# A change to a kernel

A Trainium2 kernel in raw Bass for eight cores. Each change is traced through the code before it is run; then its result is given, and at the end why.

## The inputs

From the reference program:

~~~python
D_MODEL = 1024
BATCH = 2
SEQ = 16384
DEPTH = 1
DEC_BATCH = 32
DEC_SEQ = 32
PAST_LEN = 2048
D_MIX = D_MODEL
W_A = D_MIX // 2
W_B = D_MIX - W_A
CONV_W = 3
HIST_C = CONV_W - 1
POOL_WINDOWS = (2, 4, 8, 16)
N_GROUPS_B = len(POOL_WINDOWS)
GC = W_B // N_GROUPS_B
HIST_P = max(POOL_WINDOWS) - 1
PLE_DIM = 256
PROJ_W = 4 * W_A + 2 * W_B
EPS = 1e-6
def setup_inputs(seed: int = 0) -> dict:
    key = jax.random.key(seed)
    ks = jax.random.split(key, 20)
    f32 = jnp.float32
    nrm = lambda k, shape, s: jax.random.normal(k, shape, f32) * s
    return {
        "x_prompt": nrm(ks[0], (BATCH, SEQ, D_MODEL), 1.0),
        "x_sample": nrm(ks[1], (DEC_BATCH, DEC_SEQ, D_MODEL), 1.0),
        "cache_conv": nrm(ks[2], (DEPTH, DEC_BATCH, HIST_C, W_A), 1.0),
        "cache_pool": nrm(ks[3], (DEPTH, DEC_BATCH, HIST_P, W_B), 1.0),
        "p_prompt": nrm(ks[4], (DEPTH, BATCH, SEQ, PLE_DIM), 1.0),
        "p_sample": nrm(ks[5], (DEPTH, DEC_BATCH, DEC_SEQ, PLE_DIM), 1.0),
        "g_mix": 1.0 + nrm(ks[6], (DEPTH, D_MODEL), 0.05),
        "w_in": nrm(ks[7], (DEPTH, D_MODEL, PROJ_W), D_MODEL ** -0.5),
        "conv_w": nrm(ks[8], (DEPTH, CONV_W, W_A), CONV_W ** -0.5),
        "conv_b": nrm(ks[9], (DEPTH, W_A), 0.02),
        "pool_w": nrm(ks[10], (DEPTH, N_GROUPS_B, GC, GC), GC ** -0.5),
        "pool_scale": 1.0 + nrm(ks[11], (DEPTH, W_B), 0.1),
        "w_out": nrm(ks[12], (DEPTH, D_MIX, D_MODEL), D_MIX ** -0.5),
        "g_ple": 1.0 + nrm(ks[13], (DEPTH, D_MODEL), 0.05),
        "w_ple_gate": nrm(ks[14], (DEPTH, D_MODEL, D_MODEL), D_MODEL ** -0.5),
        "w_ple": nrm(ks[15], (DEPTH, PLE_DIM, D_MODEL), PLE_DIM ** -0.5),
        "g_final": 1.0 + nrm(ks[16], (D_MODEL,), 0.05),
    }
~~~

## The kernel

This version passes the check below. Parts that the changes do not touch are left out, as marked.

~~~python
import numpy as np
from contextlib import ExitStack
import concourse.bass as bass
import concourse.mybir as mybir
from concourse.bass_utils import run_bass_kernel_spmd
F32 = mybir.dt.float32
BF16 = mybir.dt.bfloat16
AF = mybir.ActivationFunctionType
ALU = mybir.AluOpType
D = 1024
PW = 3072
PLE = 256
EPS = 1e-6
HALO = 16
NCORES = 8
def build(NPS):
    NT = NPS + 1
    NPTOK = NPS * 512
    NQ = 4 * NPS + 1
    NXB = 9
    nc = bass.Bass("TRN2", target_bir_lowering=False)
    def din(name, shape):
        return nc.dram_tensor(name, shape, F32, kind="ExternalInput").ap()
    def dout(name, shape):
        return nc.dram_tensor(name, shape, F32, kind="ExternalOutput").ap()
    xp = din("xp", [HALO + NPTOK, D])
    pp = din("pp", [NPTOK, PLE])
    xs = din("xs", [128, D])
    ps_in = din("ps", [128, PLE])
    cconvT = din("cconvT", [128, 4, 4, 2])
    cpoolT = din("cpoolT", [128, 4, 4, 15])
    w_in = din("w_in", [24, 128, D])
    w_out = din("w_out", [D, D])
    w_gate = din("w_gate", [D, D])
    w_ple = din("w_ple", [PLE, D])
    pool_w = din("pool_w", [4, 128, 128])
    prm_in = din("prm", [128, 36])
    gfin_in = din("gfin", [128, D])
    icnt_in = din("icnt", [128, 4, 16])
    ident_in = nc.dram_tensor("ident", [128, 128], BF16, kind="ExternalInput").ap()
    yp = dout("yp", [NPTOK, D])
    ys = dout("ys", [128, D])
    sconv_p = dout("sconv_p", [128, 4, 2])
    spool_p = dout("spool_p", [128, 4, 15])
    sconv_s = dout("sconv_s", [128, 4, 4, 2])
    spool_s = dout("spool_s", [128, 4, 4, 15])
    es = ExitStack()
    with es:
        def sb(name, shape, dt):
            return es.enter_context(nc.sbuf_tensor(name, shape, dt))
        def psum(name, shape, dt):
            return es.enter_context(nc.psum_tensor(name, shape, dt))
        def sem(name):
            return es.enter_context(nc.semaphore(name))
        xh = sb("xh", [128, NXB, D], F32)
        pin = sb("pin", [128, 4, PLE], F32)
        winb = sb("winb", [128, 8, PW], BF16)
        woutb = sb("woutb", [128, 8, D], BF16)
        wgb = sb("wgb", [128, 8, D], BF16)
        wpb = sb("wpb", [128, 2, D], BF16)
        pwb = sb("pwb", [128, 4, 128], BF16)
        prm = sb("prm_sb", [128, 36], F32)
        gfin = sb("gfin_sb", [128, D], F32)
        icnt = sb("icnt_sb", [128, 4, 16], F32)
        idb = sb("idb", [128, 128], BF16)
        nh = sb("nh", [128, 1], F32)
        hn = [sb(f"hn{i}", [128, D], BF16) for i in range(3)]
        pb = [sb(f"pb{i}", [128, PLE], BF16) for i in range(2)]
        hnT = [sb(f"hnT{i}", [128, 8, 512], BF16) for i in range(2)]
        hnTh = sb("hnTh", [128, 8, HALO], BF16)
        yT = [sb(f"yT{i}", [128, 8, 512], BF16) for i in range(2)]
        hn2T = [sb(f"hn2T{i}", [128, 8, 128], BF16) for i in range(2)]
        pT = [sb(f"pT{i}", [128, 2, 128], BF16) for i in range(3)]
        th = sb("th0", [128, D], F32)
        UP = [sb(f"UP{c}", [128, 1, 2 + 512], F32) for c in range(4)]
        VP = [sb(f"VP{g}", [128, 1, 16 + 512], F32) for g in range(4)]
        US = [UP[c][:, 0, 0:4 * 34].rearrange("p (s t) -> p s t", s=4) for c in range(4)]
        VS = [VP[g][:, 0, 0:4 * 48].rearrange("p (s t) -> p s t", s=4) for g in range(4)]
        tA2 = sb("tA2", [128, 512], F32)
        tA3 = sb("tA3", [128, 512], F32)
        tB1 = sb("tB1", [128, 512], F32)
        sA = sb("sA", [128, 16 + 512], F32)
        sB = sb("sB", [128, 16 + 512], F32)
        tB3 = sb("tB3", [128, 512], BF16)
        t16 = sb("t16", [128, 16], F32)
        t16h = sb("t16h", [128, 16], F32)
        st1 = sb("st1", [128, NQ], F32)
        st2 = sb("st2", [128, NQ], F32)
        st3 = sb("st3", [128, NQ], F32)
        sth = sb("sth", [128, 1], F32)
        TR = psum("TR", [128, 1024], BF16)
        NF, NTB = 4, 3
        FB = [psum(f"FB{i}", [128, 512], F32) for i in range(NF)]
        TB = [psum(f"TB{i}", [128, 512], F32) for i in range(NTB)]
        d_x = [sem(f"d_x{i}") for i in range(NXB)]
        d_p = [sem(f"d_p{i}") for i in range(4)]
        d_y = [sem(f"d_y{i}") for i in range(NXB)]
        d_stg = [sem(f"d_stg{i}") for i in range(4)]
        d_misc, d_halo, d_cache = sem("d_misc"), sem("d_halo"), sem("d_cache")
        d_statep, d_states = sem("d_statep"), sem("d_states")
        pe_a, pe_b, pe_m = sem("pe_projA"), sem("pe_projB"), sem("pe_poolmm")
        pe_hA, pe_hB = sem("pe_haloA"), sem("pe_haloB")
        pe_th, pe_tn, pe_tp, pe_to = sem("pe_trhalo"), sem("pe_trN"), sem("pe_trP"), sem("pe_trO")
        pe_w, pe_g, pe_p = sem("pe_wout"), sem("pe_gate"), sem("pe_ple")
        a_hsq, a_hhn, a_hh, a_hv = sem("a_halosq"), sem("a_halohn"), sem("a_haloh"), sem("a_halov")
        a_u, a_z, a_c, a_v, a_zb = sem("a_u"), sem("a_siluA"), sem("a_conv0"), sem("a_v"), sem("a_siluB")
        a_sq1, a_hn1, a_sq2, a_hn2 = sem("a_sq1"), sem("a_hn1"), sem("a_sq2"), sem("a_hn2")
        a_sq3, a_pb, a_th = sem("a_sq3"), sem("a_pb"), sem("a_tanh")
        v_hst, v_hT, v_hu = sem("v_halost"), sem("v_haloT"), sem("v_halou")
        v_u, v_c1, v_c2, v_y = sem("v_u"), sem("v_conv1"), sem("v_conv2"), sem("v_bconv")
        v_s, v_t16, v_pl, v_m = sem("v_sum"), sem("v_t16"), sem("v_pooled"), sem("v_mixB")
        v_s1, v_s2, v_s3 = sem("v_st1"), sem("v_st2"), sem("v_st3")
        v_nT, v_pT, v_oT = sem("v_hnT"), sem("v_pT"), sem("v_hn2T")
        v_add, v_gp, v_fin = sem("v_add"), sem("v_gateple"), sem("v_fin")
        g_nh, g_hpw = sem("g_nh"), sem("g_halopow")
        g_ya, g_uh, g_vh, g_s = sem("g_ya"), sem("g_uhist"), sem("g_vhist"), sem("g_sum")
        g_p1, g_p2, g_p3, g_add = sem("g_pow1"), sem("g_pow2"), sem("g_pow3"), sem("g_add")
        s_stg = [sem(f"s_stg{i}") for i in range(4)]
        N_MISC = 4
        def nsub(i):
            return 4 if i < NPS else 1
        def ntok(i):
            return 512 if i < NPS else 128
        gmix_b = prm[:, 0:8].unsqueeze(2).to_broadcast([128, 8, 128])
        def cw(jj, c):
            col = 16 + jj * 4 + c
            return prm[:, col:col + 1]
        def cbias(c):
            return prm[:, 28 + c:29 + c]
        def pscale(g):
            return prm[:, 32 + g:33 + g]
# ... lines 132 to 138 left out
        for gi in range(8):
# ... lines 140 to 145 left out
        STG_USES = [len([s for s in range(len(stages)) if s % 4 == v]) for v in range(4)]
        def stage_src(w):
            kind, k = w
            if kind == "in":
                return w_in[k].rearrange("p (k n) -> p k n", k=8)
            if kind == "out":
                return w_out[k * 128:(k + 1) * 128, :]
            if kind == "gate":
                return w_gate[k * 128:(k + 1) * 128, :]
            if kind == "ple":
                return w_ple[k * 128:(k + 1) * 128, :]
            return pool_w.rearrange("g c d -> c g d")
        def stage_view(w):
            v = stg_views[stage_no[w] % 4]
            if w[0] == "in":
                return v.rearrange("p (k n) -> p k n", k=8)
            if w[0] == "pool":
                return v[:, 0:512].rearrange("p (g n) -> p g n", g=4)
            return v
        def wait_landed(e, w):
            s = stage_no[w]
            e.wait_ge(d_stg[s % 4], 16 * (s // 4 + 1))
        def wait_converted(e, w):
            s = stage_no[w]
            e.wait_ge(s_stg[s % 4], s // 4 + 1)
        def consumed(w):
            return s_stg[stage_no[w] % 4]
# ... lines 173 to 175 left out
        for i in range(NT):
            for gi in range(8):
                c = gi // 2
                if gi % 2 == 0:
# ... lines 180 to 183 left out
                    if gi > 0:
                        fb_uses += [(v_m, 4 * i + c)]
                else:
                    if i == 0:
                        fb_uses += [(a_hv, c + 1)]
# ... lines 189 to 197 left out
                    if 0 <= gi - 2 < 4:
                        s.append(("tr", 4 * (i - 1) + gi - 2))
                    if gi < 4:
                        s.append(("wout", 4 * (i - 1) + gi))
                steps.append(s)
            return steps
        N_TR = {1: 0, 5: 1, 6: 2, 7: 3}
        N_NORM = {0: 0, 4: 1, 5: 2, 6: 3}
        last_q = NQ - 1
        tb_uses = []
        tr_uses = [(v_hT, 1)] + [(v_nT, j + 1) for j in range(4)]
        for i in range(NT + 1):
            todo = o_steps(i) if i < NT else [[("wout", last_q), ("tr", last_q), ("gate", last_q)]]
            for gi, s in enumerate(todo):
                for what, q in s:
                    if what == "wout":
                        tb_uses += [(v_add, 2 * q + 1), (v_add, 2 * q + 2)]
                        tr_uses += [(v_pT, q + 1)]
                    elif what == "gate":
                        tb_uses += [(a_th, 2 * q + 1), (a_th, 2 * q + 2), (v_gp, 2 * q + 1), (v_gp, 2 * q + 2)]
                    else:
                        tr_uses += [(v_oT, q + 1)]
                if i + 1 < NT and gi in N_TR and N_TR[gi] < nsub(i + 1):
                    tr_uses += [(v_nT, 4 * (i + 1) + N_TR[gi] + 1)]
        hn_uses = [("halo", 0)] + [("N", j) for j in range(4)]
        for i in range(NT):
            for gi in range(8):
                if i >= 1 and gi < 4:
                    hn_uses.append(("O", 4 * (i - 1) + gi))
                if i + 1 < NT and gi in N_NORM and N_NORM[gi] < nsub(i + 1):
                    hn_uses.append(("N", 4 * (i + 1) + N_NORM[gi]))
        hn_uses.append(("O", last_q))
        hn_at = {u: n for n, u in enumerate(hn_uses)}
        def hn_buf(u):
            return hn[hn_at[u] % 3]
        def wait_hn_free(e, u):
            n = hn_at[u] - 3
            if n >= 0:
                kind, q = hn_uses[n]
                if kind == "halo":
                    e.wait_ge(pe_th, 1)
                elif kind == "N":
                    e.wait_ge(pe_tn, q + 1)
                else:
                    e.wait_ge(pe_to, q + 1)
        def U_of(i, c):
            return UP[c] if i < NPS else US[c]
        def V_of(i, g):
            return VP[g] if i < NPS else VS[g]
        def dims(i):
            return (1, 512) if i < NPS else (4, 32)
        def v3(ap, i):
            return ap.rearrange("p (s t) -> p s t", s=dims(i)[0])
        def sv(buf, i):
            S_, T_ = dims(i)
            return buf[:, 0:S_ * (16 + T_)].rearrange("p (s t) -> p s t", s=S_)
        def sums(i, g):
            S_, T_ = dims(i)
            V, a3, b3 = V_of(i, g), sv(sA, i), sv(sB, i)
            W = 2 ** (g + 1)
            lo = 16 - (W - 2)
            steps = [(a3[:, :, lo:16 + T_], V[:, :, lo:16 + T_], V[:, :, lo - 1:15 + T_])]
            src, dst, sh = a3, b3, 2
            while 2 * sh <= W:
                lo = 16 - (W - 2 * sh)
                steps.append((dst[:, :, lo:16 + T_], src[:, :, lo:16 + T_], src[:, :, lo - sh:16 + T_ - sh]))
                src, dst, sh = dst, src, 2 * sh
            return steps, src
        fb_bank = {}
        n = 0
        for i in range(NT):
            for gi in range(8):
                c = gi // 2
                names = []
                if gi % 2 == 0:
# ... lines 273 to 275 left out
                    if gi > 0:
                        names += [("M", i, c - 1, 0)]
                else:
                    if i == 0:
                        names += [("hB", c, 0)]
# ... lines 281 to 288 left out
        for i in range(NT + 1):
            for s in o_steps(i) if i < NT else [[("wout", last_q), ("gate", last_q)]]:
                for what, q in s:
                    for name in {"wout": ["wout"], "gate": ["gate", "ple"], "tr": []}[what]:
                        tb_bank[(name, q)] = (TB[n % NTB], TB[(n + 1) % NTB])
                        n += 2
        def tensor_program(e):
            pos = {"fb": 0, "tb": 0, "tr": 0}
            def take_fb():
                n = pos["fb"]
                pos["fb"] += 1
                if n >= NF:
                    e.wait_ge(*fb_uses[n - NF])
                return FB[n % NF]
            def take_tb():
                n = pos["tb"]
                pos["tb"] += 1
                if n >= NTB:
                    e.wait_ge(*tb_uses[n - NTB])
                return TB[n % NTB]
            def take_tr():
                n = pos["tr"]
                pos["tr"] += 1
                if n >= 1:
                    e.wait_ge(*tr_uses[n - 1])
            def proj(ch, src, n, done):
                bank = take_fb()
                for k in range(8):
                    mm = e.matmul(bank[:, 0:n], lhsT=winb[:, k, ch * 128:(ch + 1) * 128], rhs=src[:, k, 0:n],
                                  start=(k == 0), stop=(k == 7))
                mm.then_inc(done, 1)
            def transposes(src, nch, rows, done):
                take_tr()
                for k in range(nch):
                    t = e.transpose(out=TR[:, k * 128:k * 128 + rows], in_=src[0:rows, k * 128:(k + 1) * 128],
                                    identity=idb[0:rows, 0:rows])
                t.then_inc(done, 1)
            def n_transposes(i, j):
                q = 4 * i + j
                e.wait_ge(a_hn1, q + 1)
                transposes(hn_buf(("N", q)), 8, 128, pe_tn)
            def pool_mm(i, g):
                n = ntok(i)
                e.wait_ge(v_pl, 4 * i + g + 1)
                bank = take_fb()
                if i == 0 and g == 0:
                    wait_converted(e, ("pool", 0))
                e.matmul(bank[:, 0:n], lhsT=pwb[:, g, :], rhs=tB3[:, 0:n], start=True, stop=True).then_inc(pe_m, 1)
            def o_wout(q):
                i, j = q // 4, q % 4
                e.wait_ge(g_ya, 4 * i + 4)
                e.wait_ge(v_m, 4 * i + 4)
                if q == 0:
                    wait_converted(e, ("out", 4))
                    wait_converted(e, ("out", 5))
                    wait_converted(e, ("out", 6))
                    wait_converted(e, ("out", 7))
                b0 = take_tb()
                b1 = take_tb()
                for k in range(8):
                    for hf, b in ((0, b0), (1, b1)):
                        mm = e.matmul(b[:, :], lhsT=yT[i % 2][:, k, j * 128:(j + 1) * 128],
                                      rhs=woutb[:, k, hf * 512:(hf + 1) * 512], start=(k == 0), stop=(k == 7))
                        if k == 7:
                            mm.then_inc(pe_w, 1)
                e.wait_ge(a_pb, q + 1)
                transposes(pb[q % 2], 2, 128, pe_tp)
            def o_tr(q):
                e.wait_ge(a_hn2, q + 1)
                transposes(hn_buf(("O", q)), 8, 128, pe_to)
            def o_gate(q):
                e.wait_ge(v_oT, q + 1)
                if q == 0:
                    wait_converted(e, ("gate", 4))
                    wait_converted(e, ("gate", 5))
                    wait_converted(e, ("gate", 6))
                    wait_converted(e, ("gate", 7))
                    wait_converted(e, ("ple", 0))
                    wait_converted(e, ("ple", 1))
                b0 = take_tb()
                b1 = take_tb()
                for k in range(8):
                    for hf, b in ((0, b0), (1, b1)):
                        mm = e.matmul(b[:, :], lhsT=hn2T[q % 2][:, k, :], rhs=wgb[:, k, hf * 512:(hf + 1) * 512],
                                      start=(k == 0), stop=(k == 7))
                        if k == 7:
                            mm.then_inc(pe_g, 1)
                e.wait_ge(v_pT, q + 1)
                b0 = take_tb()
                b1 = take_tb()
                for k in range(2):
                    for hf, b in ((0, b0), (1, b1)):
                        mm = e.matmul(b[:, :], lhsT=pT[q % 3][:, k, :], rhs=wpb[:, k, hf * 512:(hf + 1) * 512],
                                      start=(k == 0), stop=(k == 1))
                        if k == 1:
                            mm.then_inc(pe_p, 1)
            e.wait_ge(d_misc, 16 * N_MISC)
            e.wait_ge(a_hhn, 1)
            transposes(hn_buf(("halo", 0)), 8, HALO, pe_th)
            for j in range(4):
                n_transposes(0, j)
            for i in range(NT):
                n = ntok(i)
                src = hnT[i % 2]
                steps = o_steps(i)
                e.wait_ge(v_nT, 4 * i + nsub(i))
                for gi in range(8):
                    c = gi // 2
                    if i == 0:
                        for cc in groups[gi]:
                            wait_converted(e, ("in", cc))
                    if gi % 2 == 0:
                        if i == 0:
                            proj(c, hnTh, HALO, pe_hA)
                            proj(8 + c, hnTh, HALO, pe_hA)
                        proj(c, src, n, pe_a)
                        proj(8 + c, src, n, pe_a)
                        proj(12 + c, src, n, pe_a)
                        proj(4 + c, src, n, pe_a)
                        if gi > 0:
                            pool_mm(i, c - 1)
                    else:
                        if i == 0:
                            proj(16 + c, hnTh, HALO, pe_hB)
                        proj(16 + c, src, n, pe_b)
                        proj(20 + c, src, n, pe_b)
                    for what, q in steps[gi]:
                        if what == "gate":
                            o_gate(q)
                        elif what == "tr":
                            o_tr(q)
                        else:
                            o_wout(q)
                    if i + 1 < NT and gi in N_TR and N_TR[gi] < nsub(i + 1):
                        n_transposes(i + 1, N_TR[gi])
                pool_mm(i, 3)
            o_wout(last_q)
            o_tr(last_q)
            o_gate(last_q)
        def scalar_program(e):
            def square1(q):
                e.wait_ge(d_x[q % NXB], 16 * (q // NXB + 1))
                wait_hn_free(e, ("N", q))
                e.activation(out=hn_buf(("N", q))[:, :], in_=xh[:, q % NXB, :], func=AF.Square,
                             accum_out=st1[:, q:q + 1]).then_inc(a_sq1, 1)
            def scale1(q):
                e.wait_ge(g_p1, q + 1)
                e.activation(out=hn_buf(("N", q))[:, :], in_=xh[:, q % NXB, :], func=AF.Copy,
                             scale=st1[:, q:q + 1]).then_inc(a_hn1, 1)
            def square2(q):
                e.wait_ge(v_add, 2 * q + 2)
                wait_hn_free(e, ("O", q))
                e.activation(out=hn_buf(("O", q))[:, :], in_=xh[:, q % NXB, :], func=AF.Square,
                             accum_out=st2[:, q:q + 1]).then_inc(a_sq2, 1)
            def scale2(q):
                e.wait_ge(g_p2, q + 1)
                e.activation(out=hn_buf(("O", q))[:, :], in_=xh[:, q % NXB, :], func=AF.Copy,
                             scale=st2[:, q:q + 1]).then_inc(a_hn2, 1)
            def square3(q):
                e.wait_ge(g_add, q + 1)
                e.activation(out=th[:, :], in_=xh[:, q % NXB, :], func=AF.Square,
                             accum_out=st3[:, q:q + 1]).then_inc(a_sq3, 1)
            def tanh(q):
                if q == 0:
                    e.wait_ge(s_stg[1], STG_USES[1])
                else:
                    e.wait_ge(a_sq3, q)
                for hf in range(2):
                    bank = tb_bank[("gate", q)][hf]
                    e.wait_ge(pe_g, 2 * q + hf + 1)
                    e.activation(out=th[:, hf * 512:(hf + 1) * 512], in_=bank[:, :], func=AF.Tanh,
                                 scale=0.5).then_inc(a_th, 1)
            def pcast(q):
                if q >= NQ:
                    return
                e.wait_ge(d_p[q % 4], 16 * (q // 4 + 1))
                if q >= 2:
                    e.wait_ge(pe_tp, q - 1)
                e.activation(out=pb[q % 2][:], in_=pin[:, q % 4, :], func=AF.Copy).then_inc(a_pb, 1)
            def u_copy(i, c):
                n, T_ = ntok(i), dims(i)[1]
                if 1 <= i < NPS:
                    e.wait_ge(g_uh, 4 * (i - 1) + c + 1)
                if i == NPS:
                    e.wait_ge(d_cache, 16 * 8)
                e.wait_ge(pe_a, 16 * i + 4 * c + 1)
                e.activation(out=U_of(i, c)[:, :, 2:2 + T_], in_=v3(fb_bank[("A", i, c, 0)][:, 0:n], i),
                             func=AF.Copy).then_inc(a_u, 1)
            def silu_conv(i, c):
                n, T_ = ntok(i), dims(i)[1]
                e.wait_ge(g_ya, 4 * i + c)
                e.wait_ge(pe_a, 16 * i + 4 * c + 3)
                e.activation(out=tA2[:, 0:n], in_=fb_bank[("A", i, c, 2)][:, 0:n], func=AF.Silu).then_inc(a_z, 1)
                e.wait_ge(v_u, 4 * i + c + 1)
                e.activation(out=v3(tA3[:, 0:n], i), in_=U_of(i, c)[:, :, 0:T_], func=AF.Identity, scale=cw(0, c),
                             bias=cbias(c)).then_inc(a_c, 1)
            def v_copy(i, g):
                n, T_ = ntok(i), dims(i)[1]
                if 1 <= i < NPS:
                    e.wait_ge(g_vh, 4 * (i - 1) + g + 1)
                e.wait_ge(pe_b, 8 * i + 2 * g + 1)
                e.activation(out=V_of(i, g)[:, :, 16:16 + T_], in_=v3(fb_bank[("B", i, g, 0)][:, 0:n], i),
                             func=AF.Copy).then_inc(a_v, 1)
            def silu_b(i, g):
                n = ntok(i)
                e.wait_ge(v_m, 4 * i + g)
                e.wait_ge(pe_b, 8 * i + 2 * g + 2)
                e.activation(out=tB1[:, 0:n], in_=fb_bank[("B", i, g, 1)][:, 0:n], func=AF.Silu).then_inc(a_zb, 1)
            def convert(w, out, **scaled):
                wait_landed(e, w)
                e.activation(out=out, in_=stage_view(w), func=AF.Copy, **scaled).then_inc(consumed(w), 1)
            e.wait_ge(d_misc, 16 * N_MISC)
            e.wait_ge(d_halo, 16)
            e.activation(out=hn_buf(("halo", 0))[0:HALO, :], in_=th[0:HALO, :], func=AF.Square,
                         accum_out=sth[0:HALO, :]).then_inc(a_hsq, 1)
            e.wait_ge(g_hpw, 1)
            e.activation(out=hn_buf(("halo", 0))[0:HALO, :], in_=th[0:HALO, :], func=AF.Copy,
                         scale=sth[0:HALO, :]).then_inc(a_hhn, 1)
            square1(0)
# ... lines 508 to 515 left out
            for i in range(NT):
                o = 4 * (i - 1)
                for gi in range(8):
# ... lines 519 to 521 left out
                    if gi % 2 == 0:
                        if i == 0:
# ... lines 524 to 526 left out
                            e.activation(out=t16h[:, 0:HALO], in_=fb_bank[("hA", c, 0)][:, 0:HALO],
                                         func=AF.Copy).then_inc(a_hh, 1)
                        u_copy(i, c)
                    else:
                        if i == 0:
                            e.wait_ge(pe_hB, c + 1)
                            e.activation(out=VP[c][:, 0, 0:16], in_=fb_bank[("hB", c, 0)][:, 0:HALO],
                                         func=AF.Copy).then_inc(a_hv, 1)
                        v_copy(i, c)
                    if i >= 1 and 1 <= gi <= 4:
# ... lines 537 to 541 left out
                    if gi % 2 == 0:
                        silu_conv(i, c)
                    else:
                        silu_b(i, c)
                    if i == 0:
# ... lines 547 to 552 left out
                        if gi == 6:
                            for k in range(2):
                                convert(("ple", k), wpb[:, k, :], scale=0.5)
                        if gi == 7:
                            pcast(0)
                    else:
                        if 3 <= gi <= 6:
                            tanh(o + gi - 3)
# ... lines 561 to 563 left out
                    if i + 1 < NT and gi in N_NORM and N_NORM[gi] < nsub(i + 1):
                        square1(4 * (i + 1) + N_NORM[gi])
            square2(last_q)
            scale2(last_q)
            tanh(last_q)
            square3(last_q)
        def vector_program(e):
            def stat(sem_in, val, col, done):
                e.wait_ge(sem_in, val)
                e.tensor_scalar(out=col, in0=col, scalar1=1.0 / D, scalar2=EPS, op0=ALU.mult,
                                op1=ALU.add).then_inc(done, 1)
            def stat1(q):
                stat(a_sq1, q + 1, st1[:, q:q + 1], v_s1)
            def stat2(q):
                stat(a_sq2, q + 1, st2[:, q:q + 1], v_s2)
            def stat3(q):
                stat(a_sq3, q + 1, st3[:, q:q + 1], v_s3)
            def copy_hnT(q):
                i, j = q // 4, q % 4
                e.wait_ge(pe_tn, q + 1)
                e.tensor_copy(out=hnT[i % 2][:, :, j * 128:(j + 1) * 128],
                              in_=TR[:, :].rearrange("p (k t) -> p k t", k=8)).then_inc(v_nT, 1)
            def copy_hn2T(q):
                e.wait_ge(pe_to, q + 1)
                e.tensor_copy(out=hn2T[q % 2][:], in_=TR[:, :].rearrange("p (k t) -> p k t", k=8)).then_inc(v_oT, 1)
            def copy_pT(q):
                e.wait_ge(pe_tp, q + 1)
                e.tensor_copy(out=pT[q % 3][:], in_=TR[:, 0:256].rearrange("p (k t) -> p k t", k=2)).then_inc(v_pT, 1)
            def add_out(q):
                for hf in range(2):
                    x = xh[:, q % NXB, hf * 512:(hf + 1) * 512]
                    e.wait_ge(pe_w, 2 * q + hf + 1)
                    e.tensor_tensor(out=x, in0=tb_bank[("wout", q)][hf][:, :], in1=x, op=ALU.add).then_inc(v_add, 1)
            def gate_ple(q):
                for hf in range(2):
                    t = th[:, hf * 512:(hf + 1) * 512]
                    e.wait_ge(a_th, 2 * q + hf + 1)
                    e.wait_ge(pe_p, 2 * q + hf + 1)
                    e.scalar_tensor_tensor(out=t, in0=t, scalar=1.0, in1=tb_bank[("ple", q)][hf][:, :], op0=ALU.add,
                                           op1=ALU.mult).then_inc(v_gp, 1)
            def final(q):
                x = xh[:, q % NXB, :]
                e.wait_ge(g_p3, q + 1)
                e.scalar_tensor_tensor(out=x, in0=x, scalar=st3[:, q:q + 1], in1=gfin[:], op0=ALU.mult,
                                       op1=ALU.mult).then_inc(v_fin, 1)
            def u_mul(i, c):
                n, T_ = ntok(i), dims(i)[1]
                U = U_of(i, c)
                e.wait_ge(a_u, 4 * i + c + 1)
                e.wait_ge(pe_a, 16 * i + 4 * c + 2)
                e.tensor_tensor(out=U[:, :, 2:2 + T_], in0=v3(fb_bank[("A", i, c, 1)][:, 0:n], i),
                                in1=U[:, :, 2:2 + T_], op=ALU.mult).then_inc(v_u, 1)
# ... lines 616 to 628 left out
            def window_sum(i, g):
                e.wait_ge(a_v, 4 * i + g + 1)
                for n, (out, in0, in1) in enumerate(sums(i, g)[0]):
                    if n > 0:
                        e.wait_ge(v_s, 3 * i + g + n)
                    e.tensor_tensor(out=out, in0=in0, in1=in1, op=ALU.add).then_inc(v_s, 1)
            def pooled(i, g):
                n, T_ = ntok(i), dims(i)[1]
                V, fin = V_of(i, g), sums(i, g)[1]
                W = 2 ** (g + 1)
                if g < 2:
                    e.wait_ge(v_s, 3 * i + (1 if g == 0 else 3))
                else:
                    e.wait_ge(g_s, 7 * i + (3 if g == 2 else 7))
                e.wait_ge(pe_m, 4 * i + g)
                p = e.scalar_tensor_tensor(out=v3(tB3[:, 0:n], i), in0=fin[:, :, 16:16 + T_], scalar=1.0 / W,
# ... lines 645 to 652 left out
            def mix_b(i, g):
                n = ntok(i)
                e.wait_ge(a_zb, 4 * i + g + 1)
                e.wait_ge(pe_m, 4 * i + g + 1)
                e.scalar_tensor_tensor(out=yT[i % 2][:, 4 + g, 0:n], in0=fb_bank[("M", i, g, 0)][:, 0:n],
                                       scalar=pscale(g), in1=tB1[:, 0:n], op0=ALU.mult, op1=ALU.mult).then_inc(v_m, 1)
            def convert_in(gr):
                for cc in groups[gr]:
                    if cc not in win_on_pool:
                        wait_landed(e, ("in", cc))
                        e.tensor_tensor(out=winb[:, :, cc * 128:(cc + 1) * 128], in0=stage_view(("in", cc)), in1=gmix_b,
                                        op=ALU.mult).then_inc(consumed(("in", cc)), 1)
            e.wait_ge(d_misc, 16 * N_MISC)
            e.wait_ge(a_hsq, 1)
            e.tensor_scalar(out=sth[0:HALO, :], in0=sth[0:HALO, :], scalar1=1.0 / D, scalar2=EPS, op0=ALU.mult,
                            op1=ALU.add).then_inc(v_hst, 1)
            e.wait_ge(pe_th, 1)
            e.tensor_copy(out=hnTh[:], in_=TR[:, :].rearrange("p (k t) -> p k t", k=8)[:, :, 0:HALO]).then_inc(v_hT, 1)
            for j in range(4):
                stat1(j)
# ... lines 673 to 675 left out
            for i in range(NT):
                o = 4 * (i - 1)
                for gi in range(8):
# ... lines 679 to 725 left out
                    if gi == 5 and i >= 1:
                        final(o + 1)
                        pooled(i, 2)
                        gate_ple(o + 2)
                        copy_hn2T(o + 3)
                    if gi == 6:
                        if i == 0:
                            pooled(i, 2)
                            halo_u(e, 3)
                        u_mul(i, 3)
                        if i >= 1:
                            final(o + 2)
                        conv(i, 3)
                        mix_b(i, 2)
                        if i >= 1:
                            gate_ple(o + 3)
                    if i >= 1 and gi < 4:
                        copy_pT(o + gi)
                        add_out(o + gi)
                    if i + 1 < NT and gi in N_TR and N_TR[gi] < nsub(i + 1):
                        copy_hnT(4 * (i + 1) + N_TR[gi])
                    if gi == 7:
                        pooled(i, 3)
                        if i >= 1:
                            final(o + 3)
                        mix_b(i, 3)
            copy_pT(last_q)
            add_out(last_q)
            stat2(last_q)
            copy_hn2T(last_q)
            gate_ple(last_q)
            stat3(last_q)
            final(last_q)
        def halo_u(e, c):
            e.wait_ge(a_hh, c + 1)
            e.wait_ge(pe_hA, 2 * c + 2)
            e.tensor_tensor(out=UP[c][:, 0, 0:2], in0=fb_bank[("hA", c, 1)][:, HALO - 2:HALO],
                            in1=t16h[:, HALO - 2:HALO], op=ALU.mult).then_inc(v_hu, 1)
        def gpsimd_program(e):
            def power(sem_in, val, col, done):
                e.wait_ge(sem_in, val)
                e.tensor_tensor(out=col, in0=col, in1=nh[:, :], op=ALU.pow).then_inc(done, 1)
            def pow1(q):
                power(v_s1, q + 1, st1[:, q:q + 1], g_p1)
            def pow2(q):
                power(v_s2, q + 1, st2[:, q:q + 1], g_p2)
            def pow3(q):
                power(v_s3, q + 1, st3[:, q:q + 1], g_p3)
            def mix_a(i, c):
# ... lines 775 to 783 left out
                if i < NPS - 1:
                    U = UP[c]
                    e.tensor_copy(out=U[:, :, 0:2], in_=U[:, :, T_:T_ + 2]).then_inc(g_uh, 1)
            def window_sum(i, g):
                e.wait_ge(a_v, 4 * i + g + 1)
                e.wait_ge(v_pl, 4 * i + g)
                base = 7 * i + (0 if g == 2 else 3)
                for n, (out, in0, in1) in enumerate(sums(i, g)[0]):
                    if n > 0:
                        e.wait_ge(g_s, base + n)
                    e.tensor_tensor(out=out, in0=in0, in1=in1, op=ALU.add).then_inc(g_s, 1)
            def v_hist(i, g):
                if i < NPS - 1:
                    V, T_ = VP[g], 512
                    e.wait_ge(v_pl, 4 * i + g + 1)
                    e.tensor_copy(out=V[:, :, 0:16], in_=V[:, :, T_:T_ + 16]).then_inc(g_vh, 1)
            def add_gate(q):
                x = xh[:, q % NXB, :]
                e.wait_ge(v_gp, 2 * q + 2)
                e.tensor_tensor(out=x, in0=x, in1=th[:, :], op=ALU.add).then_inc(g_add, 1)
            def convert_in(gr):
                for cc in groups[gr]:
                    if cc in win_on_pool:
                        wait_landed(e, ("in", cc))
                        e.tensor_tensor(out=winb[:, :, cc * 128:(cc + 1) * 128], in0=stage_view(("in", cc)), in1=gmix_b,
                                        op=ALU.mult).then_inc(consumed(("in", cc)), 1)
# ... lines 810 to 818 left out
            for i in range(NT):
                o = 4 * (i - 1)
                for gi in range(8):
# ... lines 822 to 824 left out
                    if gi == 2 or gi == 6:
                        v_hist(i, 0 if gi == 2 else 2)
                    if i == 0 and gi == 4:
                        v_hist(i, 1)
# ... lines 829 to 845 left out
                    if i >= 1 and 3 <= gi <= 6:
                        add_gate(o + gi - 3)
            pow2(last_q)
            add_gate(last_q)
            pow3(last_q)
        def sync_program(e):
            def load_x(q):
                if q >= NQ:
                    return
                slot = q % NXB
                if q >= NXB:
                    e.wait_ge(d_y[slot], 16 * (q // NXB))
                src = xp[HALO + q * 128:HALO + (q + 1) * 128, :] if q < 4 * NPS else xs
                e.dma_start(out=xh[:, slot, :], in_=src).then_inc(d_x[slot], 16)
            def load_p(q):
                if q >= NQ:
                    return
                if q >= 4:
                    e.wait_ge(a_pb, q - 3)
                src = pp[q * 128:(q + 1) * 128, :] if q < 4 * NPS else ps_in
                e.dma_start(out=pin[:, q % 4, :], in_=src).then_inc(d_p[q % 4], 16)
            def store_y(q):
                dst = yp[q * 128:(q + 1) * 128, :] if q < 4 * NPS else ys
                e.wait_ge(v_fin, q + 1)
                e.dma_start(out=dst, in_=xh[:, q % NXB, :]).then_inc(d_y[q % NXB], 16)
            def load_stage(s):
                w = stages[s]
                if s >= 4:
                    e.wait_ge(s_stg[s % 4], s // 4)
                elif s == 1:
                    e.wait_ge(a_hhn, 1)
                e.dma_start(out=stage_view(w), in_=stage_src(w)).then_inc(d_stg[s % 4], 16)
            e.dma_start(out=prm[:], in_=prm_in).then_inc(d_misc, 16)
            e.dma_start(out=idb[:], in_=ident_in).then_inc(d_misc, 16)
            e.dma_start(out=th[0:HALO, :], in_=xp[0:HALO, :]).then_inc(d_halo, 16)
            for q in range(4):
                load_x(q)
            e.dma_start(out=gfin[:], in_=gfin_in).then_inc(d_misc, 16)
# ... lines 884 to 894 left out
            for i in range(1, NT):
# ... lines 896 to 903 left out
                for gi in range(8):
                    c = gi // 2
                    T_ = dims(i)[1]
                    if gi % 2 == 0 and i >= NPS - 1:
                        e.wait_ge(v_u, 4 * i + c + 1)
                        if i == NPS - 1:
                            e.dma_start(out=sconv_p[:, c, :], in_=UP[c][:, 0, T_:T_ + 2]).then_inc(d_statep, 16)
                        else:
                            e.dma_start(out=sconv_s[:, c, :, :], in_=US[c][:, :, T_:T_ + 2]).then_inc(d_states, 16)
                    if gi % 2 == 1 and i >= NPS - 1:
                        e.wait_ge(a_v, 4 * i + c + 1)
                        if i == NPS - 1:
                            e.dma_start(out=spool_p[:, c, :], in_=VP[c][:, 0, T_ + 1:T_ + 16]).then_inc(d_statep, 16)
                        else:
                            e.dma_start(out=spool_s[:, c, :, :], in_=VS[c][:, :, T_ + 1:T_ + 16]).then_inc(d_states, 16)
                    if gi < 4:
                        load_p(o + gi + 2)
                    else:
                        store_y(o + gi - 4)
                        load_x(o + gi - 4 + NXB)
            store_y(last_q)
            for slot in range(NXB):
                uses = len([q for q in range(NQ) if q % NXB == slot])
# ... lines 927 to 931 left out
            def _(e):
                tensor_program(e)
            @block.scalar
            def _(e):
                scalar_program(e)
            @block.vector
            def _(e):
                vector_program(e)
            @block.gpsimd
            def _(e):
                gpsimd_program(e)
            @block.sync
            def _(e):
                sync_program(e)
    return nc
def _prep_inputs(inp, NPS):
    f = lambda a: np.ascontiguousarray(np.asarray(a, dtype=np.float32))
    x_prompt, x_sample = f(inp["x_prompt"]), f(inp["x_sample"])
    p_prompt, p_sample = f(inp["p_prompt"])[0], f(inp["p_sample"])[0]
    cache_conv, cache_pool = f(inp["cache_conv"])[0], f(inp["cache_pool"])[0]
    NPTOK = NPS * 512
    B, SEQ, _ = x_prompt.shape
    cps = NCORES // B
    assert SEQ == cps * NPTOK
    cols = []
    cols += [f(inp["g_mix"])[0].reshape(8, 128)]
    cols += [f(inp["g_ple"])[0].reshape(8, 128)]
    cols += [f(inp["conv_w"])[0].reshape(12, 128)]
    cols += [f(inp["conv_b"])[0].reshape(4, 128)]
    cols += [f(inp["pool_scale"])[0].reshape(4, 128)]
    prm = np.ascontiguousarray(np.concatenate(cols, axis=0).T)
    gfin = np.ascontiguousarray(np.broadcast_to(f(inp["g_final"])[None, :], (128, D)))
    import ml_dtypes
    ident = np.eye(128, dtype=np.float32).astype(ml_dtypes.bfloat16)
    icnt_first = np.zeros((128, 4, 16), np.float32)
    icnt_rest = np.zeros((128, 4, 16), np.float32)
    for g in range(4):
        w = 2 ** (g + 1)
        icnt_first[:, g, :] = 1.0 / np.minimum(np.arange(16) + 1, w)
        icnt_rest[:, g, :] = 1.0 / w
    w_in_r = np.ascontiguousarray(f(inp["w_in"])[0].reshape(8, 128, 24, 128).transpose(2, 1, 0, 3).reshape(24, 128, D))
    shared = dict(w_in=w_in_r, w_out=f(inp["w_out"])[0], w_gate=f(inp["w_ple_gate"])[0],
                  w_ple=f(inp["w_ple"])[0], pool_w=f(inp["pool_w"])[0], prm=prm, gfin=gfin, ident=ident)
    maps = []
    for c in range(NCORES):
        b, ch = divmod(c, cps)
        s0 = ch * NPTOK
        xp = np.zeros((HALO + NPTOK, D), np.float32)
        xp[HALO:] = x_prompt[b, s0:s0 + NPTOK]
        if ch > 0:
            xp[:HALO] = x_prompt[b, s0 - HALO:s0]
        sl = slice(4 * c, 4 * c + 4)
        cc = cache_conv[sl].reshape(4, 2, 4, 128)
        cp = cache_pool[sl].reshape(4, 15, 4, 128)
        m = dict(shared)
        m.update(xp=xp, pp=np.ascontiguousarray(p_prompt[b, s0:s0 + NPTOK]),
                 xs=np.ascontiguousarray(x_sample[sl].reshape(128, D)),
                 ps=np.ascontiguousarray(p_sample[sl].reshape(128, PLE)),
                 cconvT=np.ascontiguousarray(cc.transpose(3, 2, 0, 1)),
                 cpoolT=np.ascontiguousarray(cp.transpose(3, 2, 0, 1)),
                 icnt=icnt_first if ch == 0 else icnt_rest)
        maps.append(m)
    return maps, (B, SEQ, cps)
def _assemble(results, meta, NPS):
    B, SEQ, cps = meta
    NPTOK = NPS * 512
    y_prompt = np.empty((B, SEQ, D), np.float32)
    y_sample = np.empty((32, 32, D), np.float32)
    sc_p = np.empty((1, B, 2, 512), np.float32)
    sp_p = np.empty((1, B, 15, 512), np.float32)
    sc_s = np.empty((1, 32, 2, 512), np.float32)
    sp_s = np.empty((1, 32, 15, 512), np.float32)
    for c, r in enumerate(results):
        b, ch = divmod(c, cps)
        y_prompt[b, ch * NPTOK:(ch + 1) * NPTOK] = r["yp"]
        y_sample[4 * c:4 * c + 4] = r["ys"].reshape(4, 32, D)
        sc_s[0, 4 * c:4 * c + 4] = r["sconv_s"].transpose(2, 3, 1, 0).reshape(4, 2, 512)
        sp_s[0, 4 * c:4 * c + 4] = r["spool_s"].transpose(2, 3, 1, 0).reshape(4, 15, 512)
        if ch == cps - 1:
            sc_p[0, b] = r["sconv_p"].transpose(2, 1, 0).reshape(2, 512)
            sp_p[0, b] = r["spool_p"].transpose(2, 1, 0).reshape(15, 512)
    return (y_prompt, y_sample, sc_p, sp_p, sc_s, sp_s)
_NC_CACHE = {}
def _run(inp, NPS):
    maps, meta = _prep_inputs(inp, NPS)
    if NPS not in _NC_CACHE:
        _NC_CACHE[NPS] = build(NPS)
    res = run_bass_kernel_spmd(_NC_CACHE[NPS], maps, core_ids=list(range(NCORES)))
    return _assemble(res.results, meta, NPS)
def kernel(**inputs):
    return _run(inputs, 8)
~~~

## The check

Each version is built for the chip and then run in the instruction-level simulator with its race detector on. The run must end, and the outputs must be finite and agree with the reference within bounds. A version can fail by a data race, a semaphore race, a deadlock, NaN or inf, wrong values, a read of memory that it has not written, or a refusal by the build. The simulator fills memory that was never written with NaN and refuses most reads of bytes that still belong to an earlier tile.

## Change 1, to the kernel above

~~~diff
--- before.py
+++ after.py
@@ -24,9 +24,9 @@
     def dout(name, shape):
         return nc.dram_tensor(name, shape, F32, kind="ExternalOutput").ap()
     xp = din("xp", [HALO + NPTOK, D])
-    pp = din("pp", [NPTOK, PLE])
+    ppT = din("ppT", [NPS, 4, 128, 2, 128])
     xs = din("xs", [128, D])
-    ps_in = din("ps", [128, PLE])
+    psT = din("psT", [128, 2, 128])
     cconvT = din("cconvT", [128, 4, 4, 2])
     cpoolT = din("cpoolT", [128, 4, 4, 15])
     w_in = din("w_in", [24, 128, D])
@@ -53,7 +53,7 @@
         def sem(name):
             return es.enter_context(nc.semaphore(name))
         xh = sb("xh", [128, NXB, D], F32)
-        pin = sb("pin", [128, 4, PLE], F32)
+        pin = sb("pin", [128, 4, 2, 128], F32)
         winb = sb("winb", [128, 8, PW], BF16)
         woutb = sb("woutb", [128, 8, D], BF16)
         wgb = sb("wgb", [128, 8, D], BF16)
@@ -65,7 +65,6 @@
         idb = sb("idb", [128, 128], BF16)
         nh = sb("nh", [128, 1], F32)
         hn = [sb(f"hn{i}", [128, D], BF16) for i in range(3)]
-        pb = [sb(f"pb{i}", [128, PLE], BF16) for i in range(2)]
         hnT = [sb(f"hnT{i}", [128, 8, 512], BF16) for i in range(2)]
         hnTh = sb("hnTh", [128, 8, HALO], BF16)
         yT = [sb(f"yT{i}", [128, 8, 512], BF16) for i in range(2)]
@@ -100,7 +99,7 @@
         d_statep, d_states = sem("d_statep"), sem("d_states")
         pe_a, pe_b, pe_m = sem("pe_projA"), sem("pe_projB"), sem("pe_poolmm")
         pe_hA, pe_hB = sem("pe_haloA"), sem("pe_haloB")
-        pe_th, pe_tn, pe_tp, pe_to = sem("pe_trhalo"), sem("pe_trN"), sem("pe_trP"), sem("pe_trO")
+        pe_th, pe_tn, pe_to = sem("pe_trhalo"), sem("pe_trN"), sem("pe_trO")
         pe_w, pe_g, pe_p = sem("pe_wout"), sem("pe_gate"), sem("pe_ple")
         a_hsq, a_hhn, a_hh, a_hv = sem("a_halosq"), sem("a_halohn"), sem("a_haloh"), sem("a_halov")
         a_u, a_z, a_c, a_v, a_zb = sem("a_u"), sem("a_siluA"), sem("a_conv0"), sem("a_v"), sem("a_siluB")
@@ -110,7 +109,7 @@
         v_u, v_c1, v_c2, v_y = sem("v_u"), sem("v_conv1"), sem("v_conv2"), sem("v_bconv")
         v_s, v_t16, v_pl, v_m = sem("v_sum"), sem("v_t16"), sem("v_pooled"), sem("v_mixB")
         v_s1, v_s2, v_s3 = sem("v_st1"), sem("v_st2"), sem("v_st3")
-        v_nT, v_pT, v_oT = sem("v_hnT"), sem("v_pT"), sem("v_hn2T")
+        v_nT, v_oT = sem("v_hnT"), sem("v_hn2T")
         v_add, v_gp, v_fin = sem("v_add"), sem("v_gateple"), sem("v_fin")
         g_nh, g_hpw = sem("g_nh"), sem("g_halopow")
         g_ya, g_uh, g_vh, g_s = sem("g_ya"), sem("g_uhist"), sem("g_vhist"), sem("g_sum")
@@ -212,7 +211,6 @@
                 for what, q in s:
                     if what == "wout":
                         tb_uses += [(v_add, 2 * q + 1), (v_add, 2 * q + 2)]
-                        tr_uses += [(v_pT, q + 1)]
                     elif what == "gate":
                         tb_uses += [(a_th, 2 * q + 1), (a_th, 2 * q + 2), (v_gp, 2 * q + 1), (v_gp, 2 * q + 2)]
                     else:
@@ -351,8 +349,6 @@
                                       rhs=woutb[:, k, hf * 512:(hf + 1) * 512], start=(k == 0), stop=(k == 7))
                         if k == 7:
                             mm.then_inc(pe_w, 1)
-                e.wait_ge(a_pb, q + 1)
-                transposes(pb[q % 2], 2, 128, pe_tp)
             def o_tr(q):
                 e.wait_ge(a_hn2, q + 1)
                 transposes(hn_buf(("O", q)), 8, 128, pe_to)
@@ -373,7 +369,7 @@
                                       start=(k == 0), stop=(k == 7))
                         if k == 7:
                             mm.then_inc(pe_g, 1)
-                e.wait_ge(v_pT, q + 1)
+                e.wait_ge(a_pb, q + 1)
                 b0 = take_tb()
                 b1 = take_tb()
                 for k in range(2):
@@ -462,9 +458,9 @@
                 if q >= NQ:
                     return
                 e.wait_ge(d_p[q % 4], 16 * (q // 4 + 1))
-                if q >= 2:
-                    e.wait_ge(pe_tp, q - 1)
-                e.activation(out=pb[q % 2][:], in_=pin[:, q % 4, :], func=AF.Copy).then_inc(a_pb, 1)
+                if q >= 3:
+                    e.wait_ge(pe_p, 2 * (q - 3) + 2)
+                e.activation(out=pT[q % 3][:], in_=pin[:, q % 4, :, :], func=AF.Copy).then_inc(a_pb, 1)
             def u_copy(i, c):
                 n, T_ = ntok(i), dims(i)[1]
                 if 1 <= i < NPS:
@@ -586,9 +582,6 @@
             def copy_hn2T(q):
                 e.wait_ge(pe_to, q + 1)
                 e.tensor_copy(out=hn2T[q % 2][:], in_=TR[:, :].rearrange("p (k t) -> p k t", k=8)).then_inc(v_oT, 1)
-            def copy_pT(q):
-                e.wait_ge(pe_tp, q + 1)
-                e.tensor_copy(out=pT[q % 3][:], in_=TR[:, 0:256].rearrange("p (k t) -> p k t", k=2)).then_inc(v_pT, 1)
             def add_out(q):
                 for hf in range(2):
                     x = xh[:, q % NXB, hf * 512:(hf + 1) * 512]
@@ -740,7 +733,6 @@
                         if i >= 1:
                             gate_ple(o + 3)
                     if i >= 1 and gi < 4:
-                        copy_pT(o + gi)
                         add_out(o + gi)
                     if i + 1 < NT and gi in N_TR and N_TR[gi] < nsub(i + 1):
                         copy_hnT(4 * (i + 1) + N_TR[gi])
@@ -749,7 +741,6 @@
                         if i >= 1:
                             final(o + 3)
                         mix_b(i, 3)
-            copy_pT(last_q)
             add_out(last_q)
             stat2(last_q)
             copy_hn2T(last_q)
@@ -862,8 +853,8 @@
                     return
                 if q >= 4:
                     e.wait_ge(a_pb, q - 3)
-                src = pp[q * 128:(q + 1) * 128, :] if q < 4 * NPS else ps_in
-                e.dma_start(out=pin[:, q % 4, :], in_=src).then_inc(d_p[q % 4], 16)
+                src = ppT[q // 4, q % 4] if q < 4 * NPS else psT
+                e.dma_start(out=pin[:, q % 4, :, :], in_=src).then_inc(d_p[q % 4], 16)
             def store_y(q):
                 dst = yp[q * 128:(q + 1) * 128, :] if q < 4 * NPS else ys
                 e.wait_ge(v_fin, q + 1)
@@ -984,9 +975,10 @@
         cc = cache_conv[sl].reshape(4, 2, 4, 128)
         cp = cache_pool[sl].reshape(4, 15, 4, 128)
         m = dict(shared)
-        m.update(xp=xp, pp=np.ascontiguousarray(p_prompt[b, s0:s0 + NPTOK]),
+        pp = p_prompt[b, s0:s0 + NPTOK].reshape(NPS, 4, 128, 2, 128).transpose(0, 1, 4, 3, 2)
+        ps = p_sample[sl].reshape(128, 2, 128).transpose(2, 1, 0)
+        m.update(xp=xp, ppT=np.ascontiguousarray(pp), psT=np.ascontiguousarray(ps),
                  xs=np.ascontiguousarray(x_sample[sl].reshape(128, D)),
-                 ps=np.ascontiguousarray(p_sample[sl].reshape(128, PLE)),
                  cconvT=np.ascontiguousarray(cc.transpose(3, 2, 0, 1)),
                  cpoolT=np.ascontiguousarray(cp.transpose(3, 2, 0, 1)),
                  icnt=icnt_first if ch == 0 else icnt_rest)
~~~

### Trace

**1. Diff, hunk by hunk.**
- Inputs: `pp` and `ps` become `ppT` [NPS,4,128,2,128] and `psT` [128,2,128].
- `pin` is reshaped to [128,4,2,128], still 1024 fp32 per partition.
- `pb` is deleted (1 KiB per partition freed).
- Semaphores `pe_tp` and `v_pT` are deleted.
- `tr_uses` loses its `v_pT` entry under `wout`.
- `o_wout` loses the `a_pb` wait and the two P transposes.
- `o_gate`: `v_pT` becomes `a_pb`, before the ple matmuls.
- `pcast` writes `pT[q % 3]` and, for q >= 3, waits on `pe_p` at 2(q-3)+2.
- VectorE: `copy_pT` is deleted, with two calls.
- `load_p` uses the new sources and view.
- Host: the transposed arrays are built.

**2. Is the host layout right?** `reshape(NPS, 4, 128, 2, 128)` gives (i, j, t, k, p). `transpose(0, 1, 4, 3, 2)` gives (i, j, p, k, t), the declared shape. `ppT[q // 4, q % 4]` is [128,2,128], feature in the partition and token innermost. The sample array goes (t,k,p) to (p,k,t). For `lhsT=pT[q % 3][:, k, :]`, the partition is feature k*128+p, and `w_ple[k * 128:(k + 1) * 128, :]` has the same rows. The contraction agrees, and the map keys match the `din` names. For q = 4*NPS the source is `psT`. Closed.

**3. Is the new activation legal, with initialised input?** It reads fp32 SBUF and writes bf16 SBUF, [128,2,128] on each side. `d_p[q % 4]` at 16*(q//4+1) covers the load. The slot is rewritten only after `a_pb >= q-3`, which is completion of `pcast(q-4)`. No PSUM is involved. Legal and ordered.

**4. Does the TR ring still match?** `transposes` calls `take_tr` once per call. P transposes leave both the PE sequence and `tr_uses`, one for one. The remaining `tr` and N entries keep their order. In the epilogue, `wout, tr, gate` adds only `v_oT` to `tr_uses`. The last take waits on its predecessor's copy. No off-by-one arises.

**5. Does a removed wait expose another buffer?** `o_wout` still waits on `g_ya` and `v_m` for `yT`. `add_out` waits on `pe_w`. `hn2T[q % 2]` is overwritten after `pe_to >= q+1`; transpose q is issued after gate q-2, and the Trainium skill's TensorE page says matmuls complete in program order. `pb` has no printed reader left. For `pT`, the reader waits on `a_pb >= q+1` and the writer on both halves of ple(q-3). Neither side is a data race.

**6. Can `pe_p >= 2(q-3)+2` always be reached by the time ScalarE stops there?** `pe_p` for r = q-3 is raised by the ple matmuls at the end of `o_gate(r)`. The banks come from a ring with `NTB = 3`. If gate takes uses n and n+1, ple takes n+2 and n+3. Use n+3 does `e.wait_ge(*tb_uses[n])`, and `tb_uses` for gate begins with `(a_th, 2 * q + 1)`. So `b1 = take_tb()` for ple(r) waits until the first half of `tanh(r)` has completed. Both ple banks are taken before any ple matmul is issued, so even the first ple increment stands behind it.

The necessary rule is therefore that, in ScalarE's own stream, `tanh(r)` precedes `pcast(r+3)`. The strict FIFO of ScalarE offers no way round a blocked wait.

**7. Where are they in the stream?** Printed: for i >= 1, `if 3 <= gi <= 6: tanh(o + gi - 3)`, hence `tanh(o)` at gi=3 and `tanh(o+1)` at gi=4. The pcast calls for i >= 1 are among the left-out lines; only `pcast(0)` at i=0, gi=7 is printed. What the old code forces can be bounded. `o_wout(o+gi)` is a step of PE's gi for gi < 4, and formerly ended by waiting on `a_pb >= q+1`.

`pcast(0)` sits one step before `wout(0)`, which belongs to tile 1, gi=0. The same spacing puts `pcast(o+1)` at gi=0, `pcast(o+2)` at gi=1 and `pcast(o+3)` at gi=2. That placement also suits the old two-buffer wait `pe_tp >= q-1`: `pcast(3)` then needed only P transpose 1, from PE gi=1. The placement is an inference from the printed call, not a printed line.

**8. First trips with that spacing.** q=0,1,2 have no buffer wait. In tile 1, o=0: `pcast(1)` at gi=0 and `pcast(2)` at gi=1 pass. `pcast(3)` at gi=2 waits on `pe_p >= 2`, meaning both halves of ple(0). `o_gate(0)` needs `a_hn2 >= 1` through transpose 0; that transpose is step `("tr", 0)` at gi=2. The tanh indices put gate(0) at PE gi=3. Its gate matmuls can run, but ple's second `take_tb` waits for `a_th >= 1`. `tanh(0)` is in ScalarE's gi=3, behind `pcast(3)`. ScalarE waits for `pe_p`, PE waits for `a_th`: a closed cycle.

**9. Could another placement escape?** If `pcast(o+3)` came in gi=3 after `tanh(o)`, and `pcast(o+4)` after `tanh(o+1)`, `pe_p` would be reachable. The old `wout(o+3)` wait would permit that only if gate precedes wout in PE's gi=3 list, and that line of `o_steps` is left out. A call in gi=3 after `tanh(0)` for `pcast(4)` fails too: it needs gate(1) at PE gi=4. There PE takes four FB banks for the projections and then a fifth in `pool_mm(1, 1)`, the bank that `u_copy(1, 2)` reads in ScalarE's later gi=4. So `gi < 4` placements fail at q=3 or q=4. The diff moves no call.

**10. A middle trip and the last.** For a middle tile, `pcast(o+1)` and `pcast(o+2)` wait on ple(o-2) and ple(o-1), whose tanh calls fall at gi=5 and 6 of the preceding tile; these close. Only the third and fourth calls of a tile cross the ring. For `last_q`, the wait is ple(last_q-3), after `tanh(o+1)`: the same condition.

**11. Weighing.** Layout, operand rules, TR accounting and memory ordering all close. The exposed place is the new ScalarE wait. At `pcast(3)` the old wait ended with a transpose that did not depend on tanh; the new one ends with a ple matmul that does, through the three-bank ring. With the one-step-ahead placement suggested by `pcast(0)`, a hang is forecast in tile 1 at `pcast(3)`. Doubt remains only because the later calls are left out.

Verdict before the run: it deadlocks (chance of passing: 25 in 100).

### Result

The version deadlocked.

~~~text
DeadlockException: Deadlock detected!
simulate(): machine quiescent with 5 timeline(s) still parked — deadlock:
  Core 0: ACT waits for PE, PE waits for ACT.
  Core 0: ACT is stuck at I-4625 (EventSemaphore, just before kernel.py:463): pe_ple (Sem141) is 0 and must be >= 2. PE I-717 (Matmult, kernel.py:377) would add 1, but comes 3 instructions after I-714, where PE is stuck; 65 more instructions would add to it.
  Core 0: PE is stuck at I-714 (EventSemaphore, just before kernel.py:377): a_tanh (Sem157) is 0 and must be >= 1. ACT I-4640 (Activation, kernel.py:455) would add 1, but comes 15 instructions after I-4625, where ACT is stuck; 65 more instructions would add to it.
  Core 0: DVE is stuck at I-5857 (EventSemaphore, just before kernel.py:569): a_sq2 (Sem153) is 2 and must be >= 3. ACT I-4629 (Activation, kernel.py:437) would add 1, but comes 4 instructions after I-4625, where ACT is stuck; 30 more instructions would add to it.
  Core 0: PL is stuck at I-7152 (EventSemaphore, just before kernel.py:758): v_st2 (Sem170) is 2 and must be >= 3. DVE I-5858 (TensorScalarPtr, kernel.py:569) would add 1, but comes 1 instruction after I-5857, where DVE is stuck; 30 more instructions would add to it.
  Core 0: SP is stuck at I-7786 (EventSemaphore, just before kernel.py:861): v_fin (Sem176) is 0 and must be >= 1. DVE I-5886 (TensorScalarPtr, kernel.py:600) would add 1, but comes 29 instructions after I-5857, where DVE is stuck; 32 more instructions would add to it.
~~~

## Trying a fix

Step 8 of the trace found this fault: ACT at I-4625 is `pcast(3)`, wanting `pe_ple` at 2, while PE at I-714 wants `a_tanh` at 1 from `tanh(0)`, 15 instructions behind it. A repair must let `pcast(3)` pass before `tanh(0)`; a fourth `pT` buffer does.

~~~diff
--- before.py
+++ after.py
@@ -70,5 +70,5 @@
         yT = [sb(f"yT{i}", [128, 8, 512], BF16) for i in range(2)]
         hn2T = [sb(f"hn2T{i}", [128, 8, 128], BF16) for i in range(2)]
-        pT = [sb(f"pT{i}", [128, 2, 128], BF16) for i in range(3)]
+        pT = [sb(f"pT{i}", [128, 2, 128], BF16) for i in range(4)]
         th = sb("th0", [128, D], F32)
         UP = [sb(f"UP{c}", [128, 1, 2 + 512], F32) for c in range(4)]
@@ -375,5 +375,5 @@
                 for k in range(2):
                     for hf, b in ((0, b0), (1, b1)):
-                        mm = e.matmul(b[:, :], lhsT=pT[q % 3][:, k, :], rhs=wpb[:, k, hf * 512:(hf + 1) * 512],
+                        mm = e.matmul(b[:, :], lhsT=pT[q % 4][:, k, :], rhs=wpb[:, k, hf * 512:(hf + 1) * 512],
                                       start=(k == 0), stop=(k == 1))
                         if k == 1:
@@ -459,7 +459,7 @@
                     return
                 e.wait_ge(d_p[q % 4], 16 * (q // 4 + 1))
-                if q >= 3:
-                    e.wait_ge(pe_p, 2 * (q - 3) + 2)
-                e.activation(out=pT[q % 3][:], in_=pin[:, q % 4, :, :], func=AF.Copy).then_inc(a_pb, 1)
+                if q >= 4:
+                    e.wait_ge(pe_p, 2 * (q - 4) + 2)
+                e.activation(out=pT[q % 4][:], in_=pin[:, q % 4, :, :], func=AF.Copy).then_inc(a_pb, 1)
             def u_copy(i, c):
                 n, T_ = ntok(i), dims(i)[1]
~~~

`pcast(3)` no longer waits for `pe_p`. The message's spacing, four instructions before `square2(2)`, likely puts `pcast(o + gi)` after the copy of steps 1 to 4. Then `pcast(4)` follows `tanh(0)`, and its ple matmuls precede the projection that `u_copy(1, 2)` awaited. The fourth buffer takes 512 of the 1024 bytes per partition freed by `pb`. The new index and count agree at writer and reader. The left-out calls remain the risk, a small one. Chance of passing: 90 in 100.

The patched version passed the check.

The pass confirms that a fourth `pT` buffer ends the wait cycle, with reader and writer still ordered; no hunk was tested alone and the patched version was not run on a chip. It cures the fault and gives up half the space that `pb` freed. The forecast's placement after the copy was a guess at left-out lines, and the counts speak against it: the 15 instructions to `tanh(0)` fit a cast before `v_copy`, which likely puts `pcast(4)` at the end of gi=3, still after `tanh(0)`. Nor must every repair let `pcast(3)` pass before `tanh(0)`: moving the casts behind the `tanh` calls that they need, as step 9 first considers, is another way and was not tried.

## Why change 1 failed

The rule comes from the code: a wait for buffer reuse must not need work that its own engine issues later. Before the change, `pcast` waited on `pe_tp`, raised by a P transpose that needs no `tanh` issued behind that wait, and that protected these lines.

A chip would likely hang as well (not run): the Trainium skill's TensorE page has ScalarE strictly first-in first-out and matmuls in program order, so neither wait can be passed.

The trace in hindsight. Steps 6 and 8 hold and decided it.

Step 7 rested on left-out lines and inferred that `pcast(3)` is in gi=2. The instruction counts support a place just before `square2(2)` and gi=3's `v_copy`: after the cast come two waits and `square2`, then `v_copy`, `scale2`, `silu_b` and the start of `tanh(0)`, which makes fifteen. That reading is likely, not certain.

With one call per step, `pcast(4)` then stands in gi=3. At its end, after `tanh(0)`, the patched version's wait for ple(0) can be met, as the pass bears out. Step 9's other placements were not needed, and the doubt that closes step 11 is settled.

To carry over. When a change makes a buffer's reuse wait on a later consumer, trace what that consumer itself needs, bank-ring waits included, and check that nothing it needs is issued behind the new wait on the waiting engine. Count the buffers from how many items ahead the producer runs.
